# A change to a kernel

A Trainium2 kernel in raw Bass. Each change is traced through the code before it is run; then its result is given, and at the end why.

## The inputs

From the reference program:

~~~python
D_MODEL = 1024
BATCH = 1
SEQ = 256
DEPTH = 1
D_MIX = D_MODEL
NSA_HEADS = 8
NSA_KV_GROUPS = 2
NSA_HEAD_DIM = 64
NSA_HPG = NSA_HEADS // NSA_KV_GROUPS
CMP_BLOCK = 32
CMP_STRIDE = 16
CMP_HIDDEN = 256
SLC_BLOCK = 64
SLC_TOPK = 8
WINDOW = 512
FORCE_SCORE = 1e4
GLA_HEADS = 4
GLA_DK = 64
GLA_DV = 128
GLA_GATE_RANK = 16
GLA_TAU = 16.0
GLA_CHUNK = 64
ROPE_THETA = 500000.0
ROT_DIM = NSA_HEAD_DIM // 4
D_FF = 2816
CONV_W = 3
EPS = 1e-6
Q_BLOCK = 64
NEG = -1e30
NSA_Q_W = NSA_HEADS * NSA_HEAD_DIM
NSA_KV_W = NSA_KV_GROUPS * NSA_HEAD_DIM
GLA_QK_W = GLA_HEADS * GLA_DK
GLA_V_W = GLA_HEADS * GLA_DV
IN_SPLITS = [NSA_Q_W, 6 * NSA_KV_W, 3 * NSA_HEADS, GLA_QK_W, GLA_QK_W, GLA_V_W, GLA_GATE_RANK, GLA_V_W]
D_IN = sum(IN_SPLITS)
GRID_W = 64
D_CONV = 1024
CONV_WIDTH = 3
N_HEADS = 8
N_KV_HEADS = 2
HEAD_DIM = 128
AXIS_DIM = HEAD_DIM // 2
ROPE_THETA_2 = 10000.0
Q_BLOCK_2 = 128
D_Q = N_HEADS * HEAD_DIM
D_KV = N_KV_HEADS * HEAD_DIM
N_GROUPS = 8
EXPERTS_PER_GROUP = 8
def setup_inputs(seed=0):
    out = dict(first_inputs(seed))
    for name, value in second_inputs(seed + 1).items():
        if name != "x":
            out[name + "_2"] = value
    return out
def setup_inputs(seed=0):
    import zlib
    import numpy as np
    out = dict(_drawn_inputs(seed))
    spreads = {}
    factors = {'nsa_q_norm': 3.837,
     'nsa_k_norm': 4.188,
     'cmp_pos_k': 5.382,
     'norm1_g_2': 2.675,
     'q_norm_g_2': 8.0,
     'k_norm_g_2': 8.0,
     'norm2_g_2': 3.097}
    for name, (base, spread) in spreads.items():
        noise = np.random.default_rng([zlib.crc32(name.encode()), seed]).standard_normal(out[name].shape)
        drawn = base * np.exp(spread * noise) if base else spread * noise
        out[name] = __import__('jax').numpy.asarray(drawn.astype(out[name].dtype))
    for name, factor in factors.items():
        out[name] = (out[name] * factor).astype(out[name].dtype)
    return out
~~~

## The kernel

This version passes the check below. Parts that the changes do not touch are left out, as marked.

~~~python
from contextlib import ExitStack
import numpy as np
import concourse.bass as bass
from concourse import mybir
F32 = mybir.dt.float32
I32 = mybir.dt.int32
U32 = mybir.dt.uint32
ALU = mybir.AluOpType
ACT = mybir.ActivationFunctionType
AX = mybir.AxisListType
P = 128
S = 256
D = 1024
# ... lines 14 to 36 left out
CONST_AT, _n = {}, 0
for _k, _w in CONST_COLS.items():
    CONST_AT[_k] = (_n, _n + _w)
    _n += _w
N_CONST = _n
N_KEPT = CONST_AT["iota64"][1]
def shape_constants():
    c = np.zeros((P, N_CONST), np.float32)
    def put(name, a):
        a = np.asarray(a, np.float32)
        a = a.reshape(a.shape[0], -1)
        lo, hi = CONST_AT[name]
        c[:a.shape[0], lo:hi] = a
# ... lines 50 to 77 left out
UNITS = ["cmp_in", "kv_tok", "q_tok", "gqk", "cmp1k", "cmp1v", "gv", "gout", "wout0", "wout1"]
U_FFN = len(UNITS)
UNITS += [f"up{_i}" for _i in range(FCH // 2)]
UNITS += ["downA", "downB", "downC"]
U_BLK2 = len(UNITS)
UNITS += ["q0", "q1", "kv2", "cc0", "cx0", "cb0", "cc1", "cx1", "cb1",
          "gc0", "gc1", "wco0", "wco1", "ga0", "ga1", "wao0", "wao1", "wo0", "wo1"]
UNIT = {n: i for i, n in enumerate(UNITS)}
RING = 4
RING_SLOT = ([_u % RING for _u in range(U_FFN)] + [2 + _k % 2 for _k in range(FCH // 2)] + [0, 1, 3]
# ... lines 88 to 91 left out
PRODUCTS = [("cmp_in", "DD"), ("kv_tok", "DA"), ("q_tok", "DA"), ("gqk", "DA"), ("gv", "DA"),
            ("gout", "AA"), ("wout_h0", "DD"), ("wout_h1", "DD"),
            ("q0", "DA"), ("q1", "DA"), ("kv2", "DA"),
            ("cc0", "AA"), ("cx0", "DD"), ("cb0", "DD"), ("cc1", "AA"), ("cx1", "DD"), ("cb1", "DD"),
            ("wo_h0", "DD"), ("wo_h1", "DD")]
PROD = {n: i for i, (n, _) in enumerate(PRODUCTS)}
BANKS = [(2 * (_i % 2), 2 * (_i % 2) + 1) for _i in range(len(PRODUCTS))]
BANKS[PROD["gout"]] = BANKS[PROD["gv"]]
BANKS[PROD["wout_h1"]] = (3, 4)
def earlier(step):
    return max((s for s in range(step) if BANKS[s] == BANKS[step]), default=None)
def emptied(engine, step, bank):
    flat = "".join(e for _, e in PRODUCTS[:step]) + PRODUCTS[step][1][:bank + 1]
    return flat.count(engine)
def filled(step, bank):
    return 2 * step + bank + 1
ATTN_STEPS = H2 + 2
# ... lines 109 to 117 stand in the diff
        SCHEDULE2.append(("part", _n, _q))
SEVENS = ["gc", "wco", "ga", "wao"]
ORDER7 = [5, 1, 6, 7, 2, 3, 4]
BANK7 = {1: 0, 2: 0, 6: 1, 4: 1, 5: 2, 3: 2, 7: 3}
SUMS7 = ["u2", "u3", "c22", "c12", "c21"]
# ... lines 123 to 128 stand in the diff
            return ctx.enter_context(nc.sbuf_tensor(name, shape, dt))
        def sem(name):
            return ctx.enter_context(nc.semaphore(name))
        ps = ctx.enter_context(nc.psum_tensor("ps", [P, 8, 512], F32))
        arena = sb("arena", [P, 11, 4096])
        h = sb("h", [P, 2, D])
# ... lines 135 to 143 left out
        tail = sb("tail", [P, 64])
# ... lines 145 to 149 left out
        def const(name, rows=P):
            lo, hi = CONST_AT[name]
            return consts[0:rows, lo:hi] if hi <= N_KEPT else consts_rest[0:rows, lo - N_KEPT:hi - N_KEPT]
# ... lines 153 to 156 left out
        flat0 = arena[:, 0:3, :].rearrange("p a b -> p (a b)")
        flat1 = arena[:, 6:9, :].rearrange("p a b -> p (a b)")
        def carve(flat):
            at = [0]
            def take(*shape):
# ... lines 162 to 167 left out
                elif len(shape) == 3:
# ... lines 169 to 171 left out
        spare = carve(arena[:, 3, :])
# ... lines 173 to 177 left out
        DENSE_AT = {RING_SLOT[UNIT[n]]: at for n, at in (("wao0", 4), ("wao1", 5), ("wo0", 9), ("wo1", 10))}
        def dense_at(slot):
            return arena[:, DENSE_AT[slot], :]
# ... lines 181 to 185 left out
        one, eps = tail[:, 11:12], tail[:, 12:13]
# ... lines 187 to 208 left out
        xn = s1(2, D)
# ... lines 210 to 231 left out
        q2T, k2T = b0(H2, S), b0(2, S)
# ... lines 233 to 237 left out
        cc_s, u_s, z_s = b1(4, S), b1(4, S), b1(4, S)
# ... lines 239 to 243 left out
        def down_at(i):
            place = ((arena[:, 6, :], arena[:, 7, :], flat1[:, 10240:12288], dense_slot("downA"), dense_slot("downB"),
# ... lines 246 to 284 left out
        def norm_bank(k, c, half):
            if k == 2:
                return ps[:, 4 + 2 * half + c // 4, (c % 4) * P:(c % 4 + 1) * P]
            bank = ((0, 1, 2, 3), (5, 6, 7, 2))[k][c // 2]
# ... lines 289 to 295 left out
        dve_step, act_step = sem("dve_step"), sem("act_step")
# ... lines 297 to 302 left out
        bank_filled, bank_emptied_dve, bank_emptied_act = sem("bank_filled"), sem("bank_emptied_dve"), sem("bank_emptied_act")
        emptied_sem = {"D": bank_emptied_dve, "A": bank_emptied_act}
# ... lines 305 to 327 left out
        ff_down, ffn_chain, down_loaded = sem("ff_down"), sem("ffn_chain"), sem("down_loaded")
        x_sums, w_sums, w_sums_used = sem("x_sums"), sem("w_sums"), sem("w_sums_used")
        cc_ready, conv_in, conv_mid, cbz_ready = (sem(n) for n in ("cc_ready", "conv_in", "conv_mid", "cbz_ready"))
        sq2_ready, ms2_ready, rms2_ready, roped2, turned_q2, q2T_dve, q2T_act = (sem(n) for n in (
            "sq2_ready", "ms2_ready", "rms2_ready", "roped2", "turned_q2", "q2T_dve", "q2T_act"))
# ... lines 333 to 354 left out
        w_down = t["w_down"].rearrange("(a p) n -> p a n", p=P)
        def unit_loads(name, slot):
# ... lines 357 to 361 left out
            if name[:4] == "down":
                a = {"downA": 10, "downB": 14, "downC": 18}[name]
                return [(dense_at(slot).rearrange("p (a n) -> p a n", a=4), w_down[:, a:a + 4, :])]
# ... lines 365 to 390 left out
        def _(sp):
            for half in range(2):
                sp.dma_start(h[:, half, :], t["x"][half * P:(half + 1) * P, :]).then_inc(x_in, 16)
            def released(u):
                return u + 1
            def static_units(lo, hi):
                for u in range(lo, hi):
                    if slot_before(u) is not None:
                        sp.wait_ge(dense_used, released(slot_before(u)))
                    for dst, src in unit_loads(UNITS[u], RING_SLOT[u]):
                        sp.dma_start(dst, src).then_inc(dense_loaded[RING_SLOT[u]], 16)
            sp.dma_start(consts[:, 0:P], t["consts"][:, 0:P]).then_inc(ident_in, 16)
            static_units(0, 1)
            sp.dma_start(consts[:, P:N_KEPT], t["consts"][:, P:N_KEPT]).then_inc(consts_in, 16)
            sp.dma_start(consts_rest, t["consts"][:, N_KEPT:N_CONST]).then_inc(consts_in, 16)
# ... lines 406 to 418 stand in the diff
                src = t[("w1", "w3", "w1", "w3", "w2", "w2")[k]][2 * pair:2 * pair + 2, :, lo:lo + 2048]
                return sp.dma_start(MOE_SLOTS[slot].rearrange("p (e n) -> p e n", e=2), src.rearrange("e p n -> p e n"))
            def load_whole(slot, k, expert):
                src = t[("w1", "w1", "w3", "w3", "w2", "w2")[k]][expert, :, :]
                return sp.dma_start(MOE_SLOTS[slot], src.rearrange("o p n -> p (o n)"))
            def moe_wait(unit):
                if unit < 3:
                    sp.wait_ge(attn2_done, 1)
                elif unit == 3:
                    sp.wait_ge(merged, 1)
                elif unit in (6, 7):
                    sp.wait_ge(m_turned, 4)
                elif unit < NSLOT:
                    sp.wait_ge(dense_used, released(UNIT[{4: "wao0", 5: "wao1", 8: "wo0", 9: "wo1", 10: "wo1"}[unit]]))
                else:
                    pair, k = divmod(unit - NSLOT, UNITS_PAIR)
                    if pair in HALVED:
                        sp.wait_ge((up_half, up_half, up_filled, up_filled, down_half, y_filled)[k], pair + 1)
                    else:
                        sp.wait_ge((up_filled, up_filled, up_filled, up_filled, y_filled, y_filled)[k], pair + 1)
# ... lines 439 to 446 left out
            sp.wait_ge(slots_ready, 1)
            fullest = nc.sync.value_load(cmax[0:1, 0:1], min_val=0, max_val=S)
            sp.wait_ge(scattered, SCATTERED_FIRST)
            with nc.sync.If(fullest > CAP):
                with nc.sync.Fori(0, (ROUNDS - 1) * PAIRS) as i:
                    g = i % PAIRS
                    sp.wait_ge(y_filled, i + PAIRS)
                    for k in range(UNITS_PAIR):
                        load_whole(k, k, bass.ds(g * 2 + k % 2, 1)).then_inc(over_loaded, 16)
            for half in range(2):
                for n, done in ((0, out_dve), (1, out_act)):
                    sp.wait_ge(done, half + 1)
                    sp.dma_start(out[half * P:(half + 1) * P, n * 512:(n + 1) * 512], h[:, half, n * 512:(n + 1) * 512]
                                 ).then_inc(out_done, 16)
            sp.wait_ge(out_done, 64)
        @block.gpsimd
        def _(pool):
# ... lines 464 to 466 left out
            for i, n in enumerate(("attn_norm", "ffn_norm", "norm1_g_2", "norm2_g_2")):
# ... lines 468 to 478 left out
            for i, n in enumerate(("cmp_w2_k", "cmp_w2_v")):
# ... lines 480 to 482 left out
            pool.wait_ge(bank_emptied_dve, emptied("D", PROD["wout_h1"], 1))
# ... lines 484 to 489 left out
        def _(pe):
            mm = nc.tensor.matmul
            turn = nc.tensor.transpose
            def slot_view(u):
                return dense_at(RING_SLOT[u]).rearrange("p (c n) -> p c n", c=KC)
            def norm_turn(k, src, half):
                view = src.rearrange("p a (n c) -> p a c n", c=KC)
                pe.wait_ge(xn_ready, 2 * k + half + 1)
                for c in range(KC):
                    last = turn(norm_bank(k, c, half), view[:, half, c, :], ident)
# ... lines 500 to 504 left out
            def wait_bank(step, bank):
                prior = earlier(step)
                if prior is not None:
                    eng = PRODUCTS[prior][1][bank]
                    pe.wait_ge(emptied_sem[eng], emptied(eng, prior, bank))
# ... lines 510 to 514 left out
            def part(name, xT, rows, q):
# ... lines 516 to 519 left out
                bank = q // 2
                at = BANKS[step][bank]
                if q % 2 == 0:
                    wait_bank(step, bank)
# ... lines 524 to 557 left out
            turn(ps[:, 7, 128:249], prm_rows[0:121, 1, :], ident[0:121, 0:121]).then_inc(tile_turned, 1)
            for q in range(2):
                part("kv_tok", hT, True, q)
            pe.wait_ge(bank_emptied_dve, emptied("D", PROD["cmp_in"], 1))
# ... lines 562 to 587 left out
            pe.wait_ge(bank_emptied_dve, emptied("D", PROD["cmp_in"], 0))
# ... lines 589 to 696 left out
            pe.wait_ge(bank_emptied_act, emptied("A", PROD["gqk"], 1))
# ... lines 698 to 719 left out
            turn(ps[:, 7, 256:256 + NCMP], ckv[0:NCMP, 0:P], ident[0:NCMP, 0:NCMP]).then_inc(tile_turned, 1)
# ... lines 721 to 736 left out
            pe.wait_ge(bank_emptied_dve, emptied("D", PROD["gv"], 0))
            pe.wait_ge(bank_emptied_act, emptied("A", PROD["gv"], 1))
# ... lines 739 to 749 left out
            pe.wait_ge(bank_emptied_dve, emptied("D", PROD["gqk"], 0))
# ... lines 751 to 782 left out
            wait_bank(PROD["wout_h0"], 0)
# ... lines 784 to 786 left out
            wait_bank(PROD["wout_h0"], 1)
# ... lines 788 to 799 left out
            for n in range(2):
                pe.wait_ge(bank_filled, filled(PROD["wout_h1"], n))
# ... lines 802 to 805 left out
            def ffn_up(s, loaded, k, first=False):
                slot = RING_SLOT[U_FFN + s]
# ... lines 808 to 820 left out
            u0 = U_FFN
# ... lines 822 to 825 left out
            def wait_down(i):
                if i == 0:
                    pe.wait_ge(down_loaded, 48)
                for n, first in (("downA", 5), ("downB", 7), ("downC", 9)):
                    if i == first:
                        u = UNIT[n]
# ... lines 832 to 836 left out
            def down_mm(bank, i, x, w):
                return mm(ps[:, bank, :], x, w, start=(i == 0), stop=(i == NPAIR - 1))
# ... lines 839 to 868 left out
            last.then_inc(ff_down, 1)
            for n, i in enumerate((5, 6, 7, 8, 9, 10, 0, 1, 2, 3, 4)):
                if n == 5:
                    norm_turn(2, xn2, 0)
                last = mm(ps[:, 1, :], act_all[:, 2 * i + 1, P:S], down_at(i)[:, 0, 512:1024],
                          start=(n == 0), stop=(n == NPAIR - 1))
                if i in (6, 8, 10):
# ... lines 876 to 882 stand in the diff
                              k2T[:, k // 4, :], start=True, stop=True)
                last.then_inc(scores2, 1)
            def attend(k):
                if 1 <= k <= H2:
                    i = k - 1
                    pe.wait_ge(scaled2, i + 1)
                    if i >= 1:
                        pe.wait_ge(pT2, i)
                    for kb in range(2):
                        for half in range(2):
                            last = turn(ps[:, 6, kb * S + half * P:kb * S + (half + 1) * P],
# ... lines 894 to 908 left out
            for kind, a, q in SCHEDULE2:
                if kind == "part":
                    if a in ("q0", "q1", "kv2"):
                        if a == "q0" and q % 2 == 0:
                            wait_hT(12 + 2 * q)
                        part(a, hT, True, q)
                        if a == "q0" and q == 0:
                            norm_turn(2, xn2, 1)
                    else:
                        part(a, hT, False, q)
                    if head is not None:
# ... lines 920 to 936 stand in the diff
                    head = a
            def seven(g, x, release):
                name = SEVENS[g]
                u0, u1 = UNIT[name + "0"], UNIT[name + "1"]
                w0, w1 = slot_view(u0), slot_view(u1)
                sums = x_sums7[g % 2]
                for u in (u0, u1):
                    pe.wait_ge(dense_loaded[RING_SLOT[u]], dense_loads(u))
                for n, product in enumerate(ORDER7):
                    w_sum = {5: "t1", 6: "t2", 7: "t3", 4: "t4"}.get(product)
                    x_sum7 = {5: "s1", 6: "s2", 7: "s3", 3: "s4"}.get(product)
                    if w_sum:
                        pe.wait_ge(w_sums7_ready, count7(g, W_SUMS7, w_sum))
                    if x_sum7:
                        pe.wait_ge(x_sums7_ready, count7(g, X_SUMS7, x_sum7))
                    if product == 2:
                        pe.wait_ge(seven_copied, g + 1)
                    if product in (3, 4):
                        pe.wait_ge(seven_sums, count7(g, SUMS7, {3: "c22", 4: "u2"}[product]))
                    if g >= 2 and product in (5, 6, 7):
                        pe.wait_ge(seven_sums, count7(g - 2, SUMS7, {5: "c12", 6: "c21", 7: "u3"}[product]))
                    for c in range(4):
                        lhs = {1: x[:, c, 0:P], 2: x[:, 4 + c, 0:P], 4: x[:, 4 + c, P:S], 5: sums[:, 0, c, :],
                               6: sums[:, 0, c, :], 3: sums[:, 0, c, :], 7: sums[:, 1, c, :]}[product]
                        rhs = {1: w0[:, c, :], 2: w0[:, 4 + c, :], 3: w1[:, 4 + c, :], 4: w1[:, c, :],
                               5: w_sum_a[:, c, :], 6: w_sum_a[:, c, :], 7: w_sum_b[:, c, :]}[product]
                        last = mm(bank7(g, product), lhs, rhs, start=(c == 0 and product not in (2, 3)), stop=(c == 3),
                                  skip_group_check=True)
                        if c == 0 and product == 5:
                            release()
                        if c == 0 and product == 3:
                            pe.wait_ge(seven_filled, count7(g, ORDER7, 2))
                            pe.sem_inc(dense_used, 1)
                        if g == 3 and product == 4 and c in (0, 2):
# ... lines 971 to 979 left out
            def turn_m(half, n):
                pe.wait_ge(merged, 5 + [(1, 1), (0, 0), (0, 1), (1, 0)].index((half, n)))
                for c in range(4):
                    last = turn(ps[:, M_BANK[half, n], c * P:(c + 1) * P],
                                m_tok[:, half, (4 * n + c) * P:(4 * n + c + 1) * P], ident)
                last.then_inc(m_turned, 1)
            pe.wait_ge(bank_emptied_dve, emptied("D", PROD["cx1"], 1))
# ... lines 987 to 994 left out
            def wo(half, n):
                u, step = UNIT[f"wo{n}"], PROD[f"wo_h{half}"]
# ... lines 997 to 1006 left out
            def turn_h(half, n, banks):
                pe.wait_ge(bank_emptied_dve, emptied("D", PROD[f"wo_h{half}"], n))
                for c in range(4):
                    last = turn(ps[:, banks[c // 2], c * P:(c + 1) * P], h[:, half, (4 * n + c) * P:(4 * n + c + 1) * P], ident)
# ... lines 1011 to 1033 left out
            pe.wait_ge(bank_filled, filled(PROD["wo_h1"], 0))
            pe.sem_inc(dense_used, 1)
            wo(1, 1)
            pe.wait_ge(bank_filled, filled(PROD["wo_h1"], 1))
# ... lines 1038 to 1044 left out
            def gather_slice(s, bank):
# ... lines 1046 to 1165 left out
        def _(dve):
            v = nc.vector
            steps = [0]
            def then(ins):
                steps[0] += 1
                ins.then_inc(dve_step, 1)
                dve.wait_ge(dve_step, steps[0])
# ... lines 1173 to 1197 left out
            def filled_bank(name, bank):
                step = PROD[name]
                dve.wait_ge(bank_filled, filled(step, bank))
# ... lines 1201 to 1217 left out
            last.then_inc(bank_emptied_dve, 1)
            b = filled_bank("cmp_in", 1)
            then(v.tensor_copy(gg_odd[0:40, :], b[64:104, 0:S]))
            v.tensor_tensor(gg[0:40, :], b[0:40, 0:S], gg_odd[0:40, :], ALU.add).then_inc(bank_emptied_dve, 1)
            b = filled_bank("kv_tok", 0)
            v.tensor_copy(zkv[:, 0, :], b).then_inc(bank_emptied_dve, 1)
# ... lines 1224 to 1249 left out
            v.tensor_scalar(r1[:, 16:24], ss1[:, 16:24], 1.0 / HD, EPS, ALU.mult, ALU.add).then_inc(heads_ms, 1)
# ... lines 1251 to 1265 left out
            v.tensor_copy(by_pairs(zq[:, 0, :]), b.rearrange("p (g j d) -> p g j d", g=G, j=4)
                          ).then_inc(bank_emptied_dve, 1)
# ... lines 1268 to 1271 left out
            v.tensor_scalar(r1[:, 0:16], ss1[:, 0:16], 1.0 / HD, EPS, ALU.mult, ALU.add).then_inc(heads_ms, 1)
# ... lines 1273 to 1280 left out
            v.memset(tail[:, 0:1], 0.0).then_inc(roped, 1)
            b = filled_bank("gqk", 0)
            v.tensor_copy(gq.rearrange("p a b -> p (a b)"), b).then_inc(bank_emptied_dve, 1)
# ... lines 1284 to 1286 left out
            dve.wait_ge(bank_emptied_dve, emptied("D", PROD["gqk"], 0))
            dve.wait_ge(bank_emptied_act, emptied("A", PROD["gqk"], 1))
# ... lines 1289 to 1336 left out
            v.tensor_copy(gv[:, 0, :], b).then_inc(bank_emptied_dve, 1)
# ... lines 1338 to 1345 left out
            v.tensor_scalar(r1[0:NCMP, 24:26], ss1[0:NCMP, 24:26], 1.0 / HD, EPS, ALU.mult, ALU.add).then_inc(heads_ms, 1)
# ... lines 1347 to 1354 left out
            v.memset(tail[:, 2:3], 0.0).then_inc(ck_roped, 1)
# ... lines 1356 to 1413 left out
            v.tensor_scalar(ogla_r, ogla_ss, 1.0 / GDV, EPS, ALU.mult, ALU.add).then_inc(heads_ms, 1)
# ... lines 1415 to 1434 left out
            def add_rows(half, n):
                b = filled_bank(f"wout_h{half}", n)
                o = h[:, half, n * 512:(n + 1) * 512]
                v.tensor_tensor(o, o, b, ALU.add).then_inc(bank_emptied_dve, 1)
            for half in range(2):
                for n in range(2):
                    add_rows(half, n)
                dve.wait_ge(bank_emptied_dve, emptied("D", PROD[f"wout_h{half}"], 1))
# ... lines 1443 to 1483 left out
            def sum_weights(i):
                for n, first in (("downA", 5), ("downB", 7), ("downC", 9)):
                    if i == first:
                        dve.wait_ge(dense_loaded[RING_SLOT[UNIT[n]]], dense_loads(UNIT[n]))
                if i == 0:
                    dve.wait_ge(down_loaded, 48)
# ... lines 1490 to 1512 left out
            then(v.tensor_tensor(u2, u2, ps[:, 6, :], ALU.add))
            add_rows2(0, 1, u2)
            then(v.tensor_tensor(u3, u2, ps[:, 7, :], ALU.add))
# ... lines 1516 to 1534 left out
            def heads_norm():
                dve.wait_ge(sq2_ready, 2)
                then(v.tensor_reduce(ss2, sq2.rearrange("p a (b d) -> p (a b) d", d=P), AX.X, ALU.add))
                v.tensor_scalar(r2, ss2, 1.0 / HD2, EPS, ALU.mult, ALU.add).then_inc(ms2_ready, 1)
            def heads_rope():
# ... lines 1540 to 1549 left out
                for half in range(2):
# ... lines 1551 to 1561 left out
                    then(v.tensor_tensor(x1, tm[2], tm[3], ALU.add))
                v.memset(tail[:, 3:4], 0.0).then_inc(roped2, 1)
            def empty2(name, bank):
                b = filled_bank(name, bank)
                m = int(name[-1])
                two = b.rearrange("p (a b) -> p a b", a=2)
                lo = 2 * bank
                if name in ("q0", "q1"):
                    v.tensor_copy(z2[:, 0, 512 * m:512 * (m + 1)], b).then_inc(bank_emptied_dve, 1)
                elif name == "kv2":
                    v.tensor_copy(z2[:, 0, 1024:1280], b[:, 0:256])
                    v.tensor_copy(v2[:, 0, :], b[:, 256:512]).then_inc(bank_emptied_dve, 1)
                elif name[:2] == "cx":
                    dve.wait_ge(bank_emptied_act, emptied("A", PROD["cc%d" % m], bank))
                    if m == 1:
                        dve.wait_ge(conv_mid, 1)
                    v.tensor_tensor(u_s[:, lo:lo + 2, :], two, cc_s[:, lo:lo + 2, :], ALU.mult
                                    ).then_inc(bank_emptied_dve, 1)
# ... lines 1580 to 1593 stand in the diff
                        dve.wait_ge(bank_emptied_dve, emptied("D", PROD[name], 1))
                        v.memset(tail[:, 5:6], 0.0).then_inc(cbz_ready, 2)
            def cw2(tap, c):
                return prm[:, 1, 88 + tap * 8 + c:89 + tap * 8 + c]
            def rows7(x):
                return x[:, 0:4, 0:P], x[:, 4:8, 0:P], x[:, 0:4, P:S], x[:, 4:8, P:S]
            def columns7(g):
                w0, w1 = (dense_at(RING_SLOT[UNIT[SEVENS[g] + n]]).rearrange("p (c n) -> p c n", c=KC) for n in "01")
                return w0[:, 0:4, :], w1[:, 0:4, :], w0[:, 4:8, :], w1[:, 4:8, :]
            def first_w_sums(g, part=(1, 3)):
                b11, b12, b21, b22 = columns7(g)
                if 1 in part:
                    for n in "01":
                        u = UNIT[SEVENS[g] + n]
# ... lines 1608 to 1611 left out
                if 3 in part:
# ... lines 1613 to 1615 left out
            def first_x_sums(g, x):
# ... lines 1617 to 1620 left out
                v.tensor_tensor(sums[:, 0], a21, a22, ALU.add).then_inc(x_sums7_ready, 1)
# ... lines 1622 to 1640 left out
            def sum7(g, dst, r, product, name):
                dve.wait_ge(seven_filled, count7(g, ORDER7, product))
                v.tensor_tensor(dst, r, bank7(g, product), ALU.add).then_inc(seven_sums, 1)
                dve.wait_ge(seven_sums, count7(g, SUMS7, name))
            def results(g, half, n):
                kind = SEVENS[g]
                m, gt_ = quarter(m_tok, half, n), quarter(g_tok, half, n)
                r, product, name = {(1, 1): (r3_, 5, "c22"), (0, 1): (r2_, 3, "c12"), (1, 0): (r3_, 4, "c21"),
                                    (0, 0): (None, 2, None)}[half, n]
                order = [(1, 1), (0, 0), (0, 1), (1, 0)].index((half, n))
                if kind in ("gc", "ga"):
                    if r is not None:
                        sum7(g, m if kind == "gc" else gt_, r, product, name)
# ... lines 1654 to 1657 left out
                if r is None:
                    dve.wait_ge(seven_filled, count7(g, ORDER7, product))
                    y = bank7(g, product)
                else:
                    sum7(g, r4_, r, product, name)
# ... lines 1663 to 1665 left out
                else:
                    then(v.tensor_tensor(r4_, y, gt_, ALU.mult))
                    v.tensor_tensor(m, m, r4_, ALU.add).then_inc(merged, 1)
# ... lines 1669 to 1683 left out
            dve.wait_ge(hT_act, 16)
            for kind, a, q in SCHEDULE2:
                if kind == "part":
                    if q % 2 and PRODUCTS[PROD[a]][1][q // 2] == "D":
                        empty2(a, q // 2)
                    if (a, q) == ("kv2", 3):
# ... lines 1690 to 1707 stand in the diff
                        dve.wait_ge(scores2, k + 1)
                        if k >= 2:
                            dve.wait_ge(exp2, k - 1)
                        then(v.tensor_reduce(mx2[:, k % 2, :], ps[:, 4 + k % 2, :].rearrange("p (a b) -> p a b", a=2),
                                             AX.X, ALU.max))
                        v.tensor_scalar(nmx2[:, k % 2, :], mx2[:, k % 2, :], -(HD2 ** -0.5), None, ALU.mult
# ... lines 1714 to 1732 left out
            def add_last(half, n):
                b = filled_bank(f"wo_h{half}", n)
                o = h[:, half, n * 512:(n + 1) * 512]
                v.tensor_tensor(o, o, b, ALU.add).then_inc(bank_emptied_dve, 1)
            def take_h(half, bank, n):
                dve.wait_ge(h_turned, 2 * half + 2)
                v.tensor_copy(hT[:, 4:4 + n, half * P:(half + 1) * P],
                              ps[:, bank, 0:n * P].rearrange("p (c s) -> p c s", c=n)).then_inc(hT_dve, 1)
            def route_half(half):
# ... lines 1742 to 1749 left out
                then(v.tensor_tensor(e.rearrange("p (a b) -> p a b", a=NG), l[:, NG:].rearrange("p (a b) -> p a b", a=NG),
                                     gohb[:, half, :].unsqueeze(2).to_broadcast([P, NG, EPG]), ALU.add))
# ... lines 1752 to 1756 left out
                v.tensor_tensor(assign[:, half, :], oh1[:, half, :], oh2[:, half, :], ALU.add).then_inc(assigned, 1)
            def slots_half(half):
                dve.wait_ge(assigned, half + 1)
                dve.wait_ge(ranks_ready, half + 1)
                then(v.scalar_tensor_tensor(slot[:, half, :], ps[:, 6 + half, 0:NE], 1.0, assign[:, half, :], ALU.add, ALU.mult))
# ... lines 1762 to 1826 left out
            with nc.vector.If(fullest > CAP):
                dve.wait_ge(scattered, SCATTERED_FIRST)
                with nc.vector.Fori(0, (ROUNDS - 1)) as r:
                    v.tensor_scalar(slot, slot, -float(CAP), None, ALU.add).then_inc(over_slot, 1)
# ... lines 1831 to 1852 left out
        def _(act):
            a_ = nc.scalar.activation
            steps = [0]
            def then(ins):
                steps[0] += 1
                ins.then_inc(act_step, 1)
                act.wait_ge(act_step, steps[0])
            def squares(half, n, junk, second=1):
# ... lines 1861 to 1866 left out
                else:
                    a_(rms[:, col], ssq[:, half, n:n + 1], ACT.Sqrt, scale=1.0 / D, bias=msq[:, col]).then_inc(rms_ready, 1)
            def norm_take(k, half=None):
                for c in (2, 3, 6, 7) if half is None else (4, 5, 6, 7):
                    act.wait_ge(xT_turned, 4 * k + (c // 2 + 1 if half is None else 2 * half + 2))
                    if half is None:
                        b = ps[:, ((0, 1, 2, 3), (5, 6, 7, 2))[k][c // 2], (c % 2) * S:(c % 2 + 1) * S]
                        a_(hT[:, c, :], b, ACT.Copy, scale=gcol[:, k, c:c + 1]).then_inc(hT_act, 1)
# ... lines 1875 to 1877 left out
            def filled_bank(name, bank):
                step = PROD[name]
                act.wait_ge(bank_filled, filled(step, bank))
# ... lines 1881 to 1893 left out
            a_(zkv[:, 1, :], b, ACT.Copy).then_inc(bank_emptied_act, 1)
            act.wait_ge(bank_emptied_act, emptied("A", PROD["kv_tok"], 1))
            act.wait_ge(bank_emptied_dve, emptied("D", PROD["kv_tok"], 0))
# ... lines 1897 to 1903 left out
            act.wait_ge(bank_emptied_act, emptied("A", PROD["q_tok"], 1))
            act.wait_ge(bank_emptied_dve, emptied("D", PROD["q_tok"], 0))
# ... lines 1906 to 1920 left out
            a_(gk.rearrange("p a b -> p (a b)"), b, ACT.Copy).then_inc(bank_emptied_act, 1)
            act.wait_ge(tile_turned, TURNED["qk"])
            a_(kT.rearrange("p a b -> p (a b)"), ps[:, 6, :], ACT.Copy).then_inc(qkT_act, 1)
            a_(qT[:, 2:4, :].rearrange("p a b -> p (a b)"), ps[:, 5, :], ACT.Copy).then_inc(qkT_act, 1)
# ... lines 1925 to 1933 left out
            def take_turned(k):
# ... lines 1935 to 1937 left out
                a_(pT[:, k % 2, 0, :], ps[:, 6, 0:384], ACT.Copy).then_inc(pT_act, 1)
# ... lines 1939 to 1957 left out
            a_(gv[:, 1, :], b, ACT.Copy).then_inc(bank_emptied_act, 1)
# ... lines 1959 to 1964 left out
            a_(sil[:, 0:2, :].rearrange("p a b -> p (a b)"), b, ACT.Copy).then_inc(bank_emptied_act, 1)
            act.wait_ge(tile_turned, TURNED["probs"])
            a_(pcT.rearrange("p a b -> p (a b)"), ps[:, 6, :], ACT.Copy).then_inc(pcT_ready, 1)
# ... lines 1968 to 1977 left out
            a_(sil[:, 2:4, :].rearrange("p a b -> p (a b)"), b, ACT.Copy).then_inc(bank_emptied_act, 1)
            take_turned(3)
            act.wait_ge(bank_emptied_act, emptied("A", PROD["gout"], 1))
# ... lines 1981 to 1991 left out
            a_(tail[:, 10:11], one, ACT.Sqrt)
            for half in range(2):
                for n in range(2):
                    act.wait_ge(bank_emptied_dve, emptied("D", PROD[f"wout_h{half}"], n))
# ... lines 1996 to 2013 left out
            a_(tail[:, 10:11], one, ACT.Sqrt)
# ... lines 2015 to 2023 left out
            def empty2(name, bank):
                b = filled_bank(name, bank)
                m = int(name[-1])
                if name in ("q0", "q1"):
                    a_(z2[:, 1, 512 * m:512 * (m + 1)], b, ACT.Copy).then_inc(bank_emptied_act, 1)
                elif name == "kv2":
                    a_(z2[:, 1, 1024:1280], b[:, 0:256], ACT.Copy)
                    a_(v2[:, 1, :], b[:, 256:512], ACT.Copy).then_inc(bank_emptied_act, 1)
                elif name[:2] == "cc":
                    if m == 1:
                        act.wait_ge(bank_emptied_dve, emptied("D", PROD["cx0"], 1))
                    a_(cc_s[:, 2 * bank:2 * bank + 2, :].rearrange("p a b -> p (a b)"), b, ACT.Copy
                       ).then_inc(bank_emptied_act, 1)
            for kind, a, q in SCHEDULE2:
                if kind == "part":
                    if q % 2 and PRODUCTS[PROD[a]][1][q // 2] == "A":
                        empty2(a, q // 2)
                    if (a, q) == ("kv2", 3):
                        act.wait_ge(bank_emptied_dve, emptied("D", PROD["kv2"], 0))
                        act.wait_ge(bank_emptied_act, emptied("A", PROD["kv2"], 1))
# ... lines 2044 to 2047 left out
                    if a[:2] == "cx" and q == 3:
                        m = int(a[-1])
                        act.wait_ge(bank_emptied_dve, emptied("D", PROD[a], 1))
                        if m == 1:
                            act.wait_ge(cbz_ready, 2)
                        for c in range(4):
                            last = a_(z_s[:, c, :], u_s[:, c, :], ACT.Copy,
# ... lines 2055 to 2064 stand in the diff
                        act.wait_ge(nmx_2, k + 1)
                        if k >= 2:
                            act.wait_ge(turned2, k - 1)
                        for half in range(2):
                            last = a_(p2[:, k % 2, half * S:(half + 1) * S],
                                      ps[:, 4 + k % 2, half * S:(half + 1) * S], ACT.Exp, scale=HD2 ** -0.5,
                                      bias=nmx2[:, k % 2, half:half + 1], accum_out=sum2[:, k % 2, half:half + 1])
                        last.then_inc(exp2, 1)
                    if k >= 2:
                        i = k - 2
                        act.wait_ge(o2, i + 1)
                        a_(o2T[:, i, :], ps[:, 7, (i % 2) * S:(i % 2 + 1) * S], ACT.Copy).then_inc(o2T_ready, 1)
            def gate(g):
# ... lines 2078 to 2080 left out
                a_(r1_, bank7(g, 1), ACT.Copy).then_inc(seven_copied, 1)
# ... lines 2082 to 2092 left out
            for k, (half, n, bank) in enumerate(((0, 0, 0), (1, 1, 1), (0, 1, 4), (1, 0, 7))):
                act.wait_ge(m_turned, k + 1)
                a_(mrg[:, 4 * n:4 * n + 4, half * P:(half + 1) * P], ps[:, bank, :].rearrange("p (c s) -> p c s", c=4),
                   ACT.Copy).then_inc(mrg_ready, 1)
            def last_squares(half, n):
                act.wait_ge(bank_emptied_dve, emptied("D", PROD[f"wo_h{half}"], n))
                squares(half, n, None)
            def take_h(half, n, bank):
                lo = 2 * n * half
                act.wait_ge(h_turned, 2 * half + n + 1)
                a_(hT[:, 4 * n + lo:4 * n + 4, half * P:(half + 1) * P],
                   ps[:, bank, lo * P:512].rearrange("p (c s) -> p c s", s=P), ACT.Copy).then_inc(hT_act, 1)
            a_(tail[:, 10:11], one, ACT.Sqrt)
# ... lines 2106 to 2117 left out
            def take_slice(s, bank):
                act.wait_ge(gathered, s + 1)
                for i in range(4):
                    c = 4 * (s % 2) + i
                    last = a_(xg[s // 2 % 2][:, c, :], ps[:, bank, i * P:(i + 1) * P], ACT.Copy, scale=gcol[:, 3, c:c + 1])
# ... lines 2123 to 2137 left out
            for half in range(2):
                act.wait_ge(scattered, PAIRS + half)
                a_(h[:, half, 512:1024], ps[:, 2 * half + 1, :], ACT.Copy).then_inc(out_act, 1)
SHAPES = {
    "x": (S, D), "attn_norm": (1, D), "w_in": (D, D_IN), "nsa_q_norm": (1, HD), "nsa_k_norm": (3, HD),
    "cmp_pos_k": (CMP_BLOCK, HD), "cmp_pos_v": (CMP_BLOCK, HD), "cmp_w1_k": (2048, 256), "cmp_w2_k": (256, HD),
    "cmp_w1_v": (2048, 256), "cmp_w2_v": (256, HD), "gla_w_gate2": (16, 256), "gla_b_gate": (1, 256),
    "gla_out_norm": (1, GDV), "w_out": (D, D), "ffn_norm": (1, D), "w_up": (D, 2 * FF), "conv_w": (3, 2 * FF),
    "conv_b": (1, 2 * FF), "w_down": (FF, D), "norm1_g_2": (1, D), "w_in_2": (D, D_IN2), "conv_w_2": (3, D),
    "q_norm_g_2": (1, HD2), "k_norm_g_2": (1, HD2), "w_conv_out_2": (D, D), "w_attn_out_2": (D, D),
    "w_o_2": (D, D), "norm2_g_2": (1, D), "w_group_2": (D, NG), "w_router_2": (D, NE),
    "w1_2": (NE, P, KC * DE), "w3_2": (NE, P, KC * DE), "w2_2": (NE, P, (DE // P) * D),
# ... lines 2150 to 2165 left out
~~~

## The check

Each version is built for the chip and then run in the instruction-level simulator with its race detector on. The run must end, and the outputs must be finite and agree with the reference within bounds. A version can fail by a data race, a semaphore race, a deadlock, NaN or inf, wrong values, a read of memory that it has not written, or a refusal by the build. The simulator fills memory that was never written with NaN and refuses most reads of bytes that still belong to an earlier tile.

## Change 1, to the kernel above

~~~diff
--- before.py
+++ after.py
@@ -109,9 +109,9 @@
 SCHEDULE2, _k = [], 0
 for _n in ("q0", "q1", "kv2", "cc0", "cx0"):
     SCHEDULE2 += [("part", _n, _q) for _q in range(4)]
-SCHEDULE2.append(("turn", 0, 0))
+SCHEDULE2 += [("turn", 0, 0), ("part", "cb0", 0), ("turn", 1, 0)]
 for _n in ("cb0", "cc1", "cx1", "cb1"):
-    for _q in range(4):
+    for _q in range(_n == "cb0", 4):
         if _k < ATTN_STEPS:
             SCHEDULE2.append(("attn", _k, 0))
             _k += 1
@@ -123,6 +123,7 @@
 W_SUMS7, X_SUMS7 = ["t1", "t3", "t2", "t4"], ["s1", "s3", "s2", "s4"]
 def count7(g, names, name):
     return len(names) * g + names.index(name) + 1
+TURNS2 = (((4, (8, 9)), (5, (0, 1)), (6, (2, 3)), (7, (4, 5))), ((6, (6, 7)),))
 def two_blocks(nc, t, out):
     with ExitStack() as ctx:
         def sb(name, shape, dt=F32):
@@ -406,13 +407,16 @@
             static_units(1, U_FFN + 3)
             sp.wait_ge(hT_dve, 8)
             sp.wait_ge(hT_act, 8)
-            for place, lo, n in ((6, 0, 4), (7, 4, 4)):
-                sp.dma_start(arena[:, place, :].rearrange("p (a n) -> p a n", a=n), w_down[:, lo:lo + n, :]
-                             ).then_inc(down_loaded, 16)
+            sp.dma_start(arena[:, 6, :].rearrange("p (a n) -> p a n", a=4), w_down[:, 0:4, :]).then_inc(down_loaded, 16)
+            static_units(U_FFN + 3, U_FFN + 4)
+            sp.dma_start(arena[:, 7, :].rearrange("p (a n) -> p a n", a=4), w_down[:, 4:8, :]).then_inc(down_loaded, 16)
+            static_units(U_FFN + 4, U_FFN + 5)
             sp.dma_start(down_at(4), w_down[:, 8:10, :]).then_inc(down_loaded, 16)
-            static_units(U_FFN + 3, U_FFN + 4)
-            static_units(UNIT["downA"], UNIT["downC"])
-            static_units(U_FFN + 4, UNIT["downA"])
+            static_units(U_FFN + 5, U_FFN + 6)
+            static_units(UNIT["downA"], UNIT["downB"])
+            static_units(U_FFN + 6, U_FFN + 7)
+            static_units(UNIT["downB"], UNIT["downC"])
+            static_units(U_FFN + 7, UNIT["downA"])
             static_units(UNIT["downC"], len(UNITS))
             def load_half(slot, pair, k):
                 lo = (0, 0, 2048, 2048, 0, 2048)[k]
@@ -876,7 +880,11 @@
                     last.then_inc(dense_used, 1)
             last.then_inc(ff_down, 1)
             def scores_of(k):
-                if k >= 2:
+                if k == 0:
+                    pe.wait_ge(q2T_dve, 2)
+                elif k == 1:
+                    pe.wait_ge(q2T_act, 3)
+                else:
                     pe.wait_ge(exp2, k - 1)
                 for half in range(2):
                     last = mm(ps[:, 4 + k % 2, half * S:(half + 1) * S], q2T[:, k, half * P:(half + 1) * P],
@@ -920,17 +928,16 @@
                         attend(head)
                         head = None
                 elif kind == "turn":
-                    for rnd, heads in enumerate(((0, 1, 2, 3, 4, 5, 6, 7), (8, 9))):
+                    if a == 0:
                         pe.wait_ge(roped2, 1)
-                        if rnd:
-                            pe.wait_ge(q2T_dve, 2)
-                            pe.wait_ge(q2T_act, 2)
+                    else:
+                        pe.wait_ge(q2T_act, 1)
+                    for bank, heads in TURNS2[a]:
                         for n, hh in enumerate(heads):
                             for half in range(2):
-                                last = turn(ps[:, 4 + n // 2, (n % 2) * S + half * P:(n % 2) * S + (half + 1) * P],
+                                last = turn(ps[:, bank, n * S + half * P:n * S + (half + 1) * P],
                                             z2[:, half, hh * P:(hh + 1) * P], ident)
                         last.then_inc(turned_q2, 1)
-                    pe.wait_ge(q2T_dve, 3)
                 else:
                     if a < H2:
                         scores_of(a)
@@ -1580,14 +1587,14 @@
                 elif name[:2] == "cb":
                     if bank == 0:
                         dve.wait_ge(conv_mid, m + 1)
-                        for c in range(4):
-                            v.scalar_tensor_tensor(z_s[:, c, 1:S], u_s[:, c, 0:S - 1], cw2(0, 4 * m + c),
-                                                   z_s[:, c, 1:S], ALU.mult, ALU.add)
-                        then(v.memset(tail[:, 4:5], 0.0))
-                        for c in range(4):
-                            last = v.scalar_tensor_tensor(z_s[:, c, 0:S - 1], u_s[:, c, 1:S], cw2(2, 4 * m + c),
-                                                          z_s[:, c, 0:S - 1], ALU.mult, ALU.add)
-                        then(last)
+                    for c in (lo, lo + 1):
+                        last = v.scalar_tensor_tensor(z_s[:, c, 1:S], u_s[:, c, 0:S - 1], cw2(0, 4 * m + c),
+                                                      z_s[:, c, 1:S], ALU.mult, ALU.add)
+                    then(last)
+                    for c in (lo, lo + 1):
+                        last = v.scalar_tensor_tensor(z_s[:, c, 0:S - 1], u_s[:, c, 1:S], cw2(2, 4 * m + c),
+                                                      z_s[:, c, 0:S - 1], ALU.mult, ALU.add)
+                    then(last)
                     v.tensor_tensor(cbz[:, 4 * m + lo:4 * m + lo + 2, :], two, z_s[:, lo:lo + 2, :], ALU.mult
                                     ).then_inc(bank_emptied_dve, 1)
                     if bank == 1:
@@ -1690,18 +1697,15 @@
                         heads_norm()
                     if (a, q) == ("cc0", 3):
                         heads_rope()
-                    if (a, q) == ("cb1", 1):
+                    if (a, q) == ("cx1", 3):
                         first_w_sums(0)
                         first_x_sums(0, hT)
                 elif kind == "turn":
-                    for rnd in range(2):
-                        dve.wait_ge(turned_q2, rnd + 1)
-                        if rnd == 0:
-                            for i in range(2):
-                                v.tensor_copy(q2T[:, 2 * i:2 * i + 2, :].rearrange("p a b -> p (a b)"), ps[:, 4 + i, :]
-                                              ).then_inc(q2T_dve, 1)
-                        else:
-                            v.tensor_copy(k2T.rearrange("p a b -> p (a b)"), ps[:, 4, :]).then_inc(q2T_dve, 1)
+                    if a == 0:
+                        dve.wait_ge(turned_q2, 1)
+                        v.tensor_copy(k2T.rearrange("p a b -> p (a b)"), ps[:, 4, :]).then_inc(q2T_dve, 1)
+                        dve.wait_ge(turned_q2, 2)
+                        v.tensor_copy(q2T[:, 0:2, :].rearrange("p a b -> p (a b)"), ps[:, 5, :]).then_inc(q2T_dve, 1)
                 else:
                     k = a
                     if k < H2:
@@ -2055,10 +2059,11 @@
                                       scale=prm[:, 1, 96 + 4 * m + c:97 + 4 * m + c])
                         last.then_inc(conv_mid, 1)
                 elif kind == "turn":
-                    act.wait_ge(turned_q2, 1)
-                    for i in range(2, 4):
-                        a_(q2T[:, 2 * i:2 * i + 2, :].rearrange("p a b -> p (a b)"), ps[:, 4 + i, :], ACT.Copy
-                           ).then_inc(q2T_act, 1)
+                    for n, (bank, heads) in enumerate(TURNS2[a]):
+                        if heads[0] in (2, 4, 6):
+                            act.wait_ge(turned_q2, 4 * a + n + 1)
+                            a_(q2T[:, heads[0]:heads[0] + 2, :].rearrange("p a b -> p (a b)"), ps[:, bank, :], ACT.Copy
+                               ).then_inc(q2T_act, 1)
                 else:
                     k = a
                     if k < H2:
~~~

### Trace

1. The hunks, in order.
   - `SCHEDULE2`: one `turn` becomes `turn 0`, `part cb0 0`, `turn 1`; the later loop starts cb0 at q=1.
   - `TURNS2`: bank-to-heads table, banks 4 to 7, then bank 6 again.
   - SP: the `w_down` loads and downA/downB are interleaved with up3 to up7; touches `down_loaded`, `dense_loaded`, `dense_used`.
   - `scores_of`: new waits on `q2T_dve` 2 and `q2T_act` 3.
   - PE `turn`: one `turned_q2` increment per bank, five in all.
   - DVE `cb`: the conv on `z_s`/`u_s` is split by bank.
   - DVE: `first_w_sums(0)`/`first_x_sums(0, hT)` move from (cb1,1) to (cx1,3); the DVE turn copies only k2T and heads 0,1.
   - ACT turn: copies heads 2 to 7.

2. Schedule by hand. `range(_n == "cb0", 4)` gives 1,2,3 for cb0 and 0 to 3 for the others: 15 parts for 10 attention steps. attn 0 precedes (cb0,1), attn 2 precedes (cb0,3), attn 3 precedes (cc1,0), attn 9 precedes (cx1,2). Every step is emitted and cb0 still has four parts. On PE, `head` is None at both turns, and attend(9) runs after (cx1,2), before (cx1,3).

3. Is `turned_q2` counted consistently? PE gives 1 for bank 4 (heads 8,9), 2 for bank 5 (0,1), 3 for bank 6 (2,3), 4 for bank 7 (4,5), 5 for bank 6 (6,7). DVE waits 1 and copies bank 4 to k2T, then waits 2 and copies bank 5 to `q2T[:, 0:2]`. ACT waits `4 * a + n + 1`: 3 and 4 for a=0, 5 for a=1, n=0. Each reader matches its bank. One engine makes all the increments, in order.

4. Can a bank be rewritten too early? Bank 6 in turn 1: `pe.wait_ge(q2T_act, 1)`, and ACT's first increment is the copy of heads 2,3 out of bank 6. Bank 4 for scores 0: `q2T_dve` 2 means both DVE copies finished, so k2T and heads 0,1 exist. Bank 5 for scores 1: same wait, earlier in PE order. Banks 6 and 7 for attend(1) and later: `scores_of(1)` waited `q2T_act` 3, which covers heads 2,3 / 4,5 / 6,7. That also supplies `q2T` for k=2 to 7. attend(0) does not enter the bank-6 branch shown. The removed `pe.wait_ge(q2T_dve, 3)` is fully replaced; the DVE total is now 2, ACT 3, and no printed line asks for more.

5. Entry to turn 0: banks 4 to 7 were last used by `norm_turn(2, …)`. q0 parts wait `wait_hT(12 + 2 * q)`, 16 at q=2, and DVE itself waits `hT_act` 16 before the schedule; `roped2` then follows on DVE. Banks are free and z2 is roped. `part cb0 0` uses step 13, banks (2,3), whose earlier user is cc0 (step 11, ACT). No overlap with bank 6, so the cb0 part already in bank 2 is not touched by the turn: `first_mm` acts on its own bank only, as the Trainium skill's PSUM page states.

6. Do DVE or ACT overwrite z2 while PE still turns heads 6,7? After its copies DVE goes to attn 0 and waits `scores2` 1, issued after all turns on PE. ACT waits for turned 5, then `nmx_2`. Later writes are therefore ordered after the turns.

7. Deadlock around attn? scores 0 needs DVE's turn copies, which need only PE turns 1 and 2. scores 1 needs ACT's turn 1, which needs PE's fifth group, issued before attn 0. DVE attn 0 needs scores 0. (cb0,1) on DVE waits `conv_mid` 1, given by ACT at (cx0,3), before the turns. No cycle.

8. Conv split. Bank 0 does c=0,1; bank 1 does c=2,3. For each, two updates of `z_s[:, c, 1:S]`, `then(last)`, two of `z_s[:, c, 0:S-1]`, `then(last)`, then the product. The skill's Vector engine page warns that same-engine read-after-write needs a semaphore; `then` supplies it on the last of an in-order pair. Channel indices `4 * m + c` cover 0 to 7 once.

9. Does the later bank-1 conv meet a writer? `u_s` is rewritten by cx1, after (cb0,3) in DVE order and after its `then` waits. `z_s` is rewritten by ACT for m=1 only after `cbz_ready` 2, issued after cb0 bank 1. `conv_mid` 2 is waited at cb1 bank 0 and covers all four c. These close.

10. SP order. up0 is unit 10, slots alternate 2,3; downA slot 0, downB slot 1. up3 waits `dense_used` 12 (up1), up4 13, up5 14, up6 15. downA waits wout0 (9), downB wout1 (10). Per-slot order is unchanged: slot 2 up4, up6, …; slot 3 up3, up5, …, downC. No two units' loads of one slot are in flight together, since each unit waits its predecessor's release. The three `w_down` loads stay after `hT_dve`/`hT_act` 8, and consumers wait 48, the full count.

11. Could the third `w_down` load, now behind up4 (needs up2 released), lock? PE `wait_down(0)` belongs to the down product. DVE `sum_weights(0)` waits `down_loaded` 48 and i=5 waits downA; if called ahead of DVE work that PE's release of up2 needs, it would lock, but the calls are in omitted lines. Its definition comes late in the DVE program. No printed line puts it before the ups.

12. `first_w_sums(0)` at (cx1,3). It waits for gc0 and gc1; those follow nine block-2 units, and with consecutive cycling of four slots their slots were held by cb0 and cc1, both used by then. PE's cb1 uses banks 0,1, previously cc1's, emptied by ACT, so PE does not need the stalled DVE. Loads continue.

13. Where do the sums land? Formerly at (cb1,1) all of `u_s` was dead; now `u_s` is read afterwards by cb1 and by ACT at (cx1,3), and `z_s` by cb1. If `w_sum_a`, `w_sum_b` or `x_sums7[0]` shared those bytes, values would break. Their allocation is omitted. Attention buffers are safe on PE's side: (cx1,3) being filled follows attend(9). hT is only read.

14. Weighing: every printed wait closes. The riskiest new access is PE's second use of bank 6, closed by `pe.wait_ge(q2T_act, 1)`; the residue is the placement of the sums and the position of `sum_weights`, neither printed. The forecast is a pass.

Verdict before the run: it passes the check (chance of passing: 77 in 100).

### Result

The version failed with a data race.

~~~text
PsumBankConflict: PSUM bank conflict (core 0): PE WRITE(ps) and the earlier DVE READ(ps) both use PSUM bank 0, partitions 0-31, and nothing orders them: the earlier instruction is DVE instruction #544 and engine PE is only synchronized with DVE instructions through #538.
Prior Instruction I-5850 : DVE TensorTensor wait:S[dve_step]>=111 out=[dt.float32@arena_set+28672:[[45056, 128], [1, 512]]] in=[dt.float32@ps_set:[[4096, 128], [1, 512]], dt.float32@arena_set+26624:[[45056, 128], [1, 512]]] op=AluOpType.mult  update:S[bank_emptied_dve]++1
Current Instruction I-1902 :  PE Matmult out=[dt.float32@ps_set:[[4096, 128], [1, 512]]] in=[dt.float32@arena_set+36864:[[45056, 128], [1, 512]], dt.float32@hT_set:[[2048, 128], [1, 128]]] start_tensor_calc=True stop_tensor_calc=False tile_size=(128, 128) tile_position=(0, 0) 
~~~

## Trying a fix

The prior instruction, I-5850, is DVE #544. It multiplies PSUM bank 0 by an arena operand and raises `bank_emptied_dve`, which fits `empty2("cb1", 0)`. I-1902 is PE's matmul into bank 0 from `hT` columns 0 to 127 and arena place 9, the slot of gc0: product 1 of `seven(0)`, with `BANK7[1]` = 0. PE knows DVE only through #538. The printed wait `emptied("D", PROD["cx1"], 1)` is 19; cb1's bank 0 gives increment 20. Formerly `first_w_sums(0)` and `first_x_sums(0, hT)` followed that read, so product 5's t1 and s1 waits covered it. At (cx1,3) they precede it. The repair tried here makes PE wait for 20. Raising the wait that stands before the likely call restores the old order. Bank 1 never rested on these sums: (cb1,1) already preceded its emptying.

~~~diff
--- before.py
+++ after.py
@@ -991,5 +991,5 @@
                                 m_tok[:, half, (4 * n + c) * P:(4 * n + c + 1) * P], ident)
                 last.then_inc(m_turned, 1)
-            pe.wait_ge(bank_emptied_dve, emptied("D", PROD["cx1"], 1))
+            pe.wait_ge(bank_emptied_dve, emptied("D", PROD["cb1"], 0))
             seven(0, hT, release_last)
             pe.wait_ge(o2T_ready, H2)
~~~

Count 20 includes cx1's two emptyings, so banks 2 and 3 stay covered and bank 0 is added. DVE reaches 20 through `conv_mid` 2 and cb1's first bank, which need only earlier PE work, so no cycle arises. Increment 21 follows 20 on DVE and is safe. The residue is the unprinted storage of the early sums; an overlap with `u_s` would likely have raced with ACT's read already. A pass is likely. Chance of passing: 86 in 100.

The patched version passed the check.

The pass confirms that the raised wait precedes product 1 and orders it after cb1's bank 0 read; the patched version was not run on a chip. The try rested on left-out lines for the place of the `seven(0)` call, for gc0's slot, and for where DVE makes t2 and s2, on which product 6 waits before it writes bank 1. The patch orders more than needed: product 5, in bank 2, also waits, so its overlap with that read is given up. A wait inside `seven` before product 1 would keep it.

## Why change 1 failed

A wait orders only what its producer had done, or had itself waited for, by the counted increment, so a PSUM bank's next writer on another engine needs a wait that covers the last read. Before the change, cb1's bank 0 was protected only by where the sums stood on DVE.

A chip could be harmed too: the Trainium skill's PSUM page says that a TensorE write and a VectorE read of one bank and quadrant at the same time raise `PSUM_COLLISION`.

The trace in hindsight. Steps 12 and 13 stopped short. They examined the moved `first_w_sums(0)` and `first_x_sums(0, hT)` for their loads and for where the sums land, but never asked what the sums' old position ordered. Step 12 did note that cb1 uses banks 0 and 1, but checked only cc1 emptying them before cb1, not the next writer after it.

`BANK7 = {1: 0, 2: 0, 6: 1, …}` beside cb1's `BANKS` (0, 1) showed the reuse, and the printed wait on cx1 was one increment short of it.

Step 14's "every printed wait closes" is therefore false, and bank 6 was not the riskiest access. The recounts of the schedule, of `turned_q2` and of the ring releases in steps 2, 3 and 10 hold. Step 11's possible lock is not there: PE reached the race in block 2 only after the down product, and the patched version keeps the same order of loads. Nor did the placement of the sums that step 13 left open do harm in the patched version, which leaves the sums where change 1 put them.

To carry over. When a producer is moved earlier on its engine, list every instruction that it passes, PSUM bank reads included, and for each one that the waiter must still follow, make sure that another wait covers it.
